# Sample-token attention scores: cached keys spread over both partition halves, with the query copy, score copy and host layout to match

A Trainium2 kernel in raw Bass, reviewed for correctness before it was run.

## The reference

~~~python
import jax, jax.numpy as jnp
from jax import lax
import numpy as np
D_MODEL = 1024
BATCH = 1
SEQ = 1024
DEPTH = 2
DEC_BATCH = 8
DEC_SEQ = 1
PAST_LEN = 1024
PAGE_SIZE = 128
N_MIXERS = 2
N_ATTN_LAYERS = (DEPTH + N_MIXERS - 1) // N_MIXERS
N_RET_LAYERS = DEPTH // N_MIXERS
ATTN_HEAD_DIM = 64
ATTN_HEADS = D_MODEL // ATTN_HEAD_DIM
ATTN_KV_HEADS = 4
WINDOW = 128
ROPE_THETA = 10000.0
RET_KEY_DIM = 256
RET_HEADS = D_MODEL // RET_KEY_DIM
RET_VALUE_DIM = 2 * RET_KEY_DIM
RET_CHUNK = 128
D_FF = 256 * ((8 * D_MODEL // 3 + 255) // 256)
CONV_WIDTH = 3
LN_EPS = 1e-5
GN_EPS = 1e-5
DEEPNORM_ALPHA = (2.0 * DEPTH) ** 0.25
DEEPNORM_BETA = (8.0 * DEPTH) ** -0.25
kernel_name = 'swa_sink_retention_convffn_step'
def layer_norm(x, g, b):
    xf = x.astype(jnp.float32)
    mu = jnp.mean(xf, axis=-1, keepdims=True)
    var = jnp.mean(jnp.square(xf - mu), axis=-1, keepdims=True)
    return ((xf - mu) * lax.rsqrt(var + LN_EPS) * g + b).astype(x.dtype)
def rope(x, pos):
    half = x.shape[-1] // 2
    inv_freq = ROPE_THETA ** (-jnp.arange(half, dtype=jnp.float32) / half)
    ang = pos.astype(jnp.float32)[:, None] * inv_freq[None, :]
    cos = jnp.cos(ang)[:, None, :]
    sin = jnp.sin(ang)[:, None, :]
    xf = x.astype(jnp.float32)
    x1, x2 = xf[..., :half], xf[..., half:]
    return jnp.concatenate([x1 * cos - x2 * sin, x2 * cos + x1 * sin], axis=-1).astype(x.dtype)
def retention_rotate(x, pos):
    d = x.shape[-1]
    angle = 1.0 / (10000.0 ** jnp.linspace(0.0, 1.0, d // 2, dtype=jnp.float32))
    ang = pos.astype(jnp.float32)[:, None] * angle[None, :]
    cos = jnp.cos(ang)[:, None, :]
    sin = jnp.sin(ang)[:, None, :]
    x1, x2 = x[..., 0::2], x[..., 1::2]
    return jnp.stack([x1 * cos - x2 * sin, x2 * cos + x1 * sin], axis=-1).reshape(x.shape)
def sink_attention(q, k, v, qpos, kpos, sinks):
    lead = q.shape[:-3]
    tq = q.shape[-3]
    group = ATTN_HEADS // ATTN_KV_HEADS
    qg = q.reshape(*lead, tq, ATTN_KV_HEADS, group, ATTN_HEAD_DIM)
    s = jnp.einsum('...qkgd,...skd->...kgqs', qg, k).astype(jnp.float32) * (ATTN_HEAD_DIM ** -0.5)
    rel = qpos[..., :, None] - kpos[..., None, :]
    valid = (kpos[..., None, :] >= 0) & (rel >= 0) & (rel <= WINDOW)
    s = jnp.where(valid[..., None, None, :, :], s, -jnp.inf)
    sink = sinks.astype(jnp.float32).reshape(ATTN_KV_HEADS, group, 1, 1)
    m = jnp.maximum(jnp.max(s, axis=-1, keepdims=True), sink)
    p = jnp.exp(s - m)
    w = p / (jnp.sum(p, axis=-1, keepdims=True) + jnp.exp(sink - m))
    o = jnp.einsum('...kgqs,...skd->...qkgd', w.astype(v.dtype), v)
    return o.reshape(*lead, tq, ATTN_HEADS, ATTN_HEAD_DIM)
def attn_project(x, w_qkv):
    b, t, _ = x.shape
    qkv = x @ w_qkv
    nq = ATTN_HEADS * ATTN_HEAD_DIM
    nkv = ATTN_KV_HEADS * ATTN_HEAD_DIM
    q = qkv[..., :nq].reshape(b, t, ATTN_HEADS, ATTN_HEAD_DIM)
    k = qkv[..., nq:nq + nkv].reshape(b, t, ATTN_KV_HEADS, ATTN_HEAD_DIM)
    v = qkv[..., nq + nkv:].reshape(b, t, ATTN_KV_HEADS, ATTN_HEAD_DIM)
    return q, k, v
def swa_prompt(x, w_qkv, sinks, w_o):
    b, t, _ = x.shape
    nb = t // WINDOW
    pos = jnp.arange(t)
    q, k, v = attn_project(x, w_qkv)
    q = rope(q, pos)
    k = rope(k, pos)
    def band(z):
        zb = z.reshape(b, nb, WINDOW, ATTN_KV_HEADS, ATTN_HEAD_DIM)
        prev = jnp.concatenate([jnp.zeros_like(zb[:, :1]), zb[:, :-1]], axis=1)
        return jnp.concatenate([prev, zb], axis=2)
    qb = q.reshape(b, nb, WINDOW, ATTN_HEADS, ATTN_HEAD_DIM)
    qpos = pos.reshape(nb, WINDOW)
    kpos = qpos[:, :1] - WINDOW + jnp.arange(2 * WINDOW)[None, :]
    o = sink_attention(qb, band(k), band(v), qpos, kpos, sinks)
    out = o.reshape(b, t, ATTN_HEADS * ATTN_HEAD_DIM) @ w_o
    return out, k[:, t - WINDOW:], v[:, t - WINDOW:]
def swa_sample(x, k_buf, v_buf, w_qkv, sinks, w_o):
    b, t, _ = x.shape
    pos = PAST_LEN + jnp.arange(t)
    q, k, v = attn_project(x, w_qkv)
    q = rope(q, pos)
    k = rope(k, pos)
    kc = jnp.concatenate([k_buf.astype(k.dtype), k], axis=1)
    vc = jnp.concatenate([v_buf.astype(v.dtype), v], axis=1)
    kpos = PAST_LEN - WINDOW + jnp.arange(WINDOW + t)
    o = sink_attention(q, kc, vc, pos, kpos, sinks)
    out = o.reshape(b, t, ATTN_HEADS * ATTN_HEAD_DIM) @ w_o
    return out, kc[:, t:], vc[:, t:]
def retention_chunkwise(q, k, v, s0, chunk):
    b, t, h, dk = q.shape
    dv = v.shape[-1]
    nc = t // chunk
    log_gamma = jnp.log(1.0 - 2.0 ** (-5.0 - jnp.arange(RET_HEADS, dtype=jnp.float32)))
    idx = jnp.arange(chunk, dtype=jnp.float32)
    rel = idx[:, None] - idx[None, :]
    decay_in = jnp.where(rel[None] >= 0, jnp.exp(log_gamma[:, None, None] * jnp.maximum(rel, 0.0)[None]), 0.0)
    q_decay = jnp.exp(log_gamma[None, :] * (idx[:, None] + 1.0))
    k_decay = jnp.exp(log_gamma[None, :] * (chunk - 1.0 - idx[:, None]))
    chunk_decay = jnp.exp(log_gamma * chunk)
    qc = jnp.moveaxis(q.reshape(b, nc, chunk, h, dk), 1, 0)
    kc = jnp.moveaxis(k.reshape(b, nc, chunk, h, dk), 1, 0)
    vc = jnp.moveaxis(v.reshape(b, nc, chunk, h, dv), 1, 0)
    def step(s, inp):
        qi, ki, vi = inp
        inner = jnp.einsum('bihd,bjhd->bhij', qi, ki) * decay_in
        o = jnp.einsum('bhij,bjhe->bihe', inner, vi)
        o = o + jnp.einsum('bihd,bhde->bihe', qi, s) * q_decay[None, :, :, None]
        s = s * chunk_decay[None, :, None, None] + jnp.einsum('bjhd,bjhe->bhde', ki * k_decay[None, :, :, None], vi)
        return s, o
    s_new, o = lax.scan(step, s0, (qc, kc, vc))
    return jnp.moveaxis(o, 0, 1).reshape(b, t, h, dv), s_new
def retention_mixer(x, s0, pos, chunk, w_in, w_o):
    b, t, _ = x.shape
    hcat = x @ w_in
    nqk = RET_HEADS * RET_KEY_DIM
    nv = RET_HEADS * RET_VALUE_DIM
    q = hcat[..., :nqk].reshape(b, t, RET_HEADS, RET_KEY_DIM).astype(jnp.float32)
    k = hcat[..., nqk:2 * nqk].reshape(b, t, RET_HEADS, RET_KEY_DIM).astype(jnp.float32)
    v = hcat[..., 2 * nqk:2 * nqk + nv].reshape(b, t, RET_HEADS, RET_VALUE_DIM).astype(jnp.float32)
    g = hcat[..., 2 * nqk + nv:].astype(jnp.float32)
    q = retention_rotate(q, pos)
    k = retention_rotate(k, pos) * (RET_KEY_DIM ** -0.5)
    o, s_new = retention_chunkwise(q, k, v, s0.astype(jnp.float32), chunk)
    mu = jnp.mean(o, axis=-1, keepdims=True)
    var = jnp.mean(jnp.square(o - mu), axis=-1, keepdims=True)
    o = ((o - mu) * lax.rsqrt(var + GN_EPS)).reshape(b, t, nv)
    out = (jax.nn.silu(g) * o).astype(x.dtype) @ w_o
    return out, s_new
def conv_ffn(x, buf, w_in, conv_w, conv_b, w_out):
    t = x.shape[1]
    u = x @ w_in
    a, g = u[..., :D_FF], u[..., D_FF:]
    ext = jnp.concatenate([buf.astype(a.dtype), a], axis=1)
    c = conv_b + ext[:, 0:t] * conv_w[0]
    for j in range(1, CONV_WIDTH):
        c = c + ext[:, j:j + t] * conv_w[j]
    h = jax.nn.silu(c) * g
    return h @ w_out, ext[:, t:]
def setup_inputs(seed: int = 0) -> dict:
    key = jax.random.key(seed)
    ks = jax.random.split(key, 20)
    def nrm(k, shape, scale):
        return jax.random.normal(k, shape, jnp.float32) * scale
    qkv_dim = (ATTN_HEADS + 2 * ATTN_KV_HEADS) * ATTN_HEAD_DIM
    ret_in_dim = 2 * RET_HEADS * RET_KEY_DIM + 2 * RET_HEADS * RET_VALUE_DIM
    return {
        'x_prompt': nrm(ks[0], (BATCH, SEQ, D_MODEL), 1.0),
        'x_sample': nrm(ks[1], (DEC_BATCH, DEC_SEQ, D_MODEL), 1.0),
        'cache_k_win': nrm(ks[2], (N_ATTN_LAYERS, DEC_BATCH, WINDOW, ATTN_KV_HEADS, ATTN_HEAD_DIM), 1.0),
        'cache_v_win': nrm(ks[3], (N_ATTN_LAYERS, DEC_BATCH, WINDOW, ATTN_KV_HEADS, ATTN_HEAD_DIM), 1.0),
        'state_ret': nrm(ks[4], (N_RET_LAYERS, DEC_BATCH, RET_HEADS, RET_KEY_DIM, RET_VALUE_DIM), 0.1),
        'state_conv': nrm(ks[5], (DEPTH, DEC_BATCH, CONV_WIDTH - 1, D_FF), 1.0),
        'attn_w_qkv': nrm(ks[6], (N_ATTN_LAYERS, D_MODEL, qkv_dim), D_MODEL ** -0.5),
        'attn_sinks': nrm(ks[7], (N_ATTN_LAYERS, ATTN_HEADS), 0.5),
        'attn_w_o': nrm(ks[8], (N_ATTN_LAYERS, ATTN_HEADS * ATTN_HEAD_DIM, D_MODEL), DEEPNORM_BETA * (ATTN_HEADS * ATTN_HEAD_DIM) ** -0.5),
        'ret_w_in': nrm(ks[9], (N_RET_LAYERS, D_MODEL, ret_in_dim), D_MODEL ** -0.5),
        'ret_w_o': nrm(ks[10], (N_RET_LAYERS, RET_HEADS * RET_VALUE_DIM, D_MODEL), DEEPNORM_BETA * (RET_HEADS * RET_VALUE_DIM) ** -0.5),
        'ffn_w_in': nrm(ks[11], (DEPTH, D_MODEL, 2 * D_FF), D_MODEL ** -0.5),
        'ffn_conv_w': nrm(ks[12], (DEPTH, CONV_WIDTH, D_FF), CONV_WIDTH ** -0.5),
        'ffn_conv_b': nrm(ks[13], (DEPTH, D_FF), 0.02),
        'ffn_w_out': nrm(ks[14], (DEPTH, D_FF, D_MODEL), DEEPNORM_BETA * D_FF ** -0.5),
        'ln_mix_g': 1.0 + nrm(ks[15], (DEPTH, D_MODEL), 0.02),
        'ln_mix_b': nrm(ks[16], (DEPTH, D_MODEL), 0.02),
        'ln_ffn_g': 1.0 + nrm(ks[17], (DEPTH, D_MODEL), 0.02),
        'ln_ffn_b': nrm(ks[18], (DEPTH, D_MODEL), 0.02),
    }
def reference(x_prompt, x_sample, cache_k_win, cache_v_win, state_ret, state_conv,
              attn_w_qkv, attn_sinks, attn_w_o, ret_w_in, ret_w_o,
              ffn_w_in, ffn_conv_w, ffn_conv_b, ffn_w_out,
              ln_mix_g, ln_mix_b, ln_ffn_g, ln_ffn_b):
    xp, xs = x_prompt, x_sample
    bp, tp = xp.shape[0], xp.shape[1]
    ts = xs.shape[1]
    pos_p = jnp.arange(tp)
    pos_s = PAST_LEN + jnp.arange(ts)
    kp_l, vp_l, ks_l, vs_l, rp_l, rs_l, cp_l, cs_l = [], [], [], [], [], [], [], []
    for i in range(DEPTH):
        j = i // N_MIXERS
        if i % N_MIXERS == 0:
            mp, kp, vp = swa_prompt(xp, attn_w_qkv[j], attn_sinks[j], attn_w_o[j])
            ms, ksm, vsm = swa_sample(xs, cache_k_win[j], cache_v_win[j], attn_w_qkv[j], attn_sinks[j], attn_w_o[j])
            kp_l.append(kp)
            vp_l.append(vp)
            ks_l.append(ksm)
            vs_l.append(vsm)
        else:
            s0 = jnp.zeros((bp, RET_HEADS, RET_KEY_DIM, RET_VALUE_DIM), jnp.float32)
            mp, rp = retention_mixer(xp, s0, pos_p, RET_CHUNK, ret_w_in[j], ret_w_o[j])
            ms, rs = retention_mixer(xs, state_ret[j], pos_s, ts, ret_w_in[j], ret_w_o[j])
            rp_l.append(rp)
            rs_l.append(rs)
        xp = layer_norm(DEEPNORM_ALPHA * xp + mp, ln_mix_g[i], ln_mix_b[i])
        xs = layer_norm(DEEPNORM_ALPHA * xs + ms, ln_mix_g[i], ln_mix_b[i])
        buf0 = jnp.zeros((bp, CONV_WIDTH - 1, D_FF), xp.dtype)
        fp, cp = conv_ffn(xp, buf0, ffn_w_in[i], ffn_conv_w[i], ffn_conv_b[i], ffn_w_out[i])
        fs, cs = conv_ffn(xs, state_conv[i], ffn_w_in[i], ffn_conv_w[i], ffn_conv_b[i], ffn_w_out[i])
        cp_l.append(cp)
        cs_l.append(cs)
        xp = layer_norm(DEEPNORM_ALPHA * xp + fp, ln_ffn_g[i], ln_ffn_b[i])
        xs = layer_norm(DEEPNORM_ALPHA * xs + fs, ln_ffn_g[i], ln_ffn_b[i])
    return (xp, xs,
            jnp.stack(kp_l), jnp.stack(vp_l), jnp.stack(rp_l), jnp.stack(cp_l),
            jnp.stack(ks_l), jnp.stack(vs_l), jnp.stack(rs_l), jnp.stack(cs_l))
_drawn_inputs = setup_inputs
def setup_inputs(seed=0):
    import zlib
    import numpy as np
    out = dict(_drawn_inputs(seed))
    spreads = {}
    factors = {'attn_sinks': 46.471, 'ffn_conv_b': 8.0}
    for name, (base, spread) in spreads.items():
        noise = np.random.default_rng([zlib.crc32(name.encode()), seed]).standard_normal(out[name].shape)
        drawn = base * np.exp(spread * noise) if base else spread * noise
        out[name] = __import__('jax').numpy.asarray(drawn.astype(out[name].dtype))
    for name, factor in factors.items():
        out[name] = (out[name] * factor).astype(out[name].dtype)
    return out
~~~

## The kernel before

This version passed the check below.

Parts that the change does not touch are left out, as marked.

~~~python
import math
import numpy as np
import concourse.bass as bass
from concourse import mybir
from contextlib import ExitStack
F32 = mybir.dt.float32
F32R = mybir.dt.float32r
ALU = mybir.AluOpType
ACT = mybir.ActivationFunctionType
AXX = mybir.AxisListType.X
P = 128
D = 1024
SEQ = 1024
NS = 8
TOK = SEQ + NS
KT = D // P
NCH = 3
CH = TOK // NCH
HD = 64
NG = 4
GH = 4
W = 128
NB = SEQ // W
RH = 4
RK = 256
RV = 512
FF = 2816
FT = FF // P
ALPHA = (2.0 * 2) ** 0.25
EPS = 1e-5
NEG = -1e30
LN_BIG = -3e38
SLAB = 1024
RAW = 3
NT = 12
BASE = 640
REGION = 165152
TOP = 229344
NI = RH * NB
BATCH = 2
TH = TOK // 2
TQ = TOK // 4
HALF = SLAB // 2
PAIRS_UP = FT - BATCH
H_PIECES = BATCH * NCH + PAIRS_UP
CONVS = 3 * H_PIECES
N_DOWN = 6
H_LOADS = N_DOWN * NCH
# ... lines 49 to 51 left out
UNIT_OF_PRODUCT = (0, 1, 3, 4, 2, 5, 6)
PRODUCT_OF_UNIT = (0, 1, 4, 2, 3, 5, 6)
SOURCE_OF_UNIT = ((0, 0), (0, 1), (1, 1), (1, 1), (0, 0), (0, 1), (1, 0))
SUM_OF_UNIT = (0, 0, 0, 1, 3, 4, 2)
PRODUCT_BANKS = ((0, 1, 3, 0, 2, 3, 0), (4, 5, 6, 4, 7, 6, 4))
# ... lines 57 to 96 left out
JOBS = job_order()
J = {key: n + 1 for n, key in enumerate(JOBS)}
# ... lines 99 to 144 left out
N_UNITS = len(UNITS)
U_LAST = N_UNITS - 4
# ... lines 147 to 153 left out
DUE = due_table()
UNIT_OF_SLAB = {}
RAW_END = {}
# ... lines 157 to 168 left out
LO_POOL, LO_NTH = lo_table()
# ... lines 170 to 183 left out
FFN_SEMS = {
# ... lines 185 to 187 left out
    "comb0": ("T", "probs", NB * NG), "comb1": ("T", "expd", NB * NG), "copied0": ("T", "heads_hi", NB * NG),
    "copied1": ("T", "pt_in", NB * NG), "hd_hi": ("T", "s_sc", NG), "hd_lo": ("T", "s_tr", NG),
}
START = {name: count for name, (_, _, count) in FFN_SEMS.items()}
# ... lines 192 to 216 left out
EV = evac_table()
# ... lines 218 to 255 left out
BANK, BEFORE = bank_table()
PAIRS = [(key[1], key[2] // 2, key[3]) for key in JOBS if key[0] == "p" and key[2] in (1, 3)]
# ... lines 258 to 280 left out
FILL = fillers()
SEMS = ("w_mean raw_in0 raw_in1 raw_in2 hi_done lo_pool lo_done jobs x_in0 x_in1 x_in2 x_in3 c_in e_in g_in x_hi x_lo yadd "
# ... lines 283 to 285 left out
ATT_SEMS = ("table_in turn_in cache_in rope_t v_in v_fp qk back t_hi t_lo score shifted small small2 expd "
            "inv probs pt pt_in heads heads_hi heads_lo kv_out win_out s_sc s_scc "
            "s_tr s_mx s_ex s_p s_pt s_ptc s_o s_of s_oh s_ol dchain").split()
RET_SEMS = ("m_in dec_in cq0 cq1 cv cg0 cg1 turned q_hi q_lo v_hi v_lo k_hi k_lo inner inn i_hi i_lo kv state out_ "
# ... lines 290 to 297 left out
LAST_SPLIT = (3, 5)
SUM_TILES = 6
# ... lines 300 to 307 left out
PIECES = ((0, W), (W, 3 * W), (3 * W, 6 * W), (6 * W, TOK))
KR, VR = 3, 6
class Kit:
    pass
def build(nc, A):
    ctx = ExitStack()
    with ctx:
        K = Kit()
        K.A = A
        K.S = {n: ctx.enter_context(nc.semaphore(n)) for n in SEMS}
        K.T = {n: ctx.enter_context(nc.semaphore("a_" + n)) for n in ATT_SEMS}
        K.R = {n: ctx.enter_context(nc.semaphore("r_" + n)) for n in RET_SEMS}
        for name, (of, old, _) in FFN_SEMS.items():
            K.S[name] = (K.S if of == "S" else K.T)[old]
        K.bank = [ctx.enter_context(nc.psum_tensor(f"bank{n}", [P, 512], F32)) for n in range(8)]
# ... lines 323 to 344 left out
        K.past = sb("past", [P, FT, 2, NS])
        K.cout = sb("cout", [P, FT * 10])
        sb = place(REGION)
        K.ab = sb("f_ab", [P, 2, 2 + TOK])
        K.cv = sb("f_cv", [P, 3, CH])
        K.v = K.cv[:, :, :].rearrange("p a n -> p (a n)")
        at_t2 = REGION + 8288 + 4128
        K.t2h = sb("x_t2h", [P, 2, 4, TH], F32R)
        K.t2l = sb("x_t2l", [P, 2, 4, TH], F32R)
        K.t1h = sb("x_t1h", [P, 4, TH], F32R)
        K.t1l = sb("x_t1l", [P, 4, TH], F32R)
        K.wm = sb("f_wm", [P, 4])
        K.lr = sb("f_lr", [P, CH])
        sb = place(at_t2 + 32 * TH)
        K.t2r = sb("x_t2r", [P, 2, 4, TH])
        sb = place(at_t2 + 80 * TH)
        K.t1r = sb("x_t1r", [P, 4, TH])
        sb = place(at_t2)
        K.ha = (sb("h_ah", [P, 4, TOK], F32R), sb("h_al", [P, 4, TOK], F32R))
        K.h0 = (sb("h_0h", [P, BATCH, TOK], F32R), sb("h_0l", [P, BATCH, TOK], F32R))
        sb = place(REGION + 49568)
        K.ms = sb("n_ms", [P, CH])
        K.sq = sb("n_sq", [P, KT, CH])
        sb = place(REGION)
        K.lsq = sb("n_lsq", [P, KT, CH])
        sb = place(REGION)
        K.hs = sb("h_in", [P, 2, 4, CH])
        at_x = BASE + 4 * SLAB * (RAW + 12)
        sb = place(at_x + 4 * KT * TOK)
        K.xr = sb("x_r", [P, 4, TOK])
        sb = place(at_x)
        K.hb = (sb("h_bh", [P, 4, TOK], F32R), sb("h_bl", [P, 4, TOK], F32R))
        K.zh = sb("zh", [P, 4, SLAB], F32R)
        K.zl = sb("zl", [P, 4, SLAB], F32R)
        K.g, K.hs0 = [], []
        for i in range(2):
            sb = place(BASE + 4 * SLAB * (RAW + 6 * i + 4))
            K.g.append(sb(f"f_g{i}", [P, TOK]))
            K.hs0.append(sb(f"h_in0{i}", [P, BATCH, CH]))
        sb = place(REGION)
        K.a_v = sb("a_v", [P, VR, HD])
        K.a_vf = sb("a_vf", [P, HD])
        K.a_vs = sb("a_vs", [NS, HD])
        K.a_qk = sb("a_qk", [P, 2, 384])
        K.a_prob = sb("a_prob", [P, 2, GH, 2 * W])
        K.a_st = sb("a_st", [P, 8, GH])
        K.a_pt = sb("a_pt", [P, 2, GH * W])
        K.a_oh = sb("a_oh", [P, 2, TOK], F32R)
        K.a_ol = sb("a_ol", [P, 2, TOK], F32R)
        K.a_sq = sb("a_sq", [HD, 5, NS])
        K.a_kc = sb("a_kc", [HD, NS, W])
        K.a_vc = sb("a_vc", [P, NS, HD])
        K.a_ss = sb("a_ss", [P, 32])
        K.a_new = sb("a_new", [32, NS + 1])
        K.a_of = sb("a_of", [P, 2, NS])
        K.a_sp = sb("a_sp", [32, W + 1])
        K.a_sst = sb("a_sst", [32, 8])
        K.a_spt = sb("a_spt", [P, 32])
        K.a_dg = sb("a_dg", [32, 32])
        K.a_pn = sb("a_pn", [NS, 32])
        K.mask = sb("mask", [P, 3 * W])
        K.sinkb = sb("sinkb", [P, NG * GH])
        K.sinkc = sb("sinkc", [32, NG])
        K.same = sb("same", [32, NS])
        K.a_t1 = sb("a_t1", [P, 2, 320])
        K.a_t2 = sb("a_t2", [P, 2, 320])
        sb("a_gap", [P, 1024])
        K.a_sm = sb("a_sm", [P, GH, 2 * W])
        K.a_qh = sb("a_qh", [P, 256], F32R)
        K.a_ql = sb("a_ql", [P, 256], F32R)
        K.a_kh = sb("a_kh", [P, KR * W], F32R)
        K.a_kl = sb("a_kl", [P, KR * W], F32R)
        K.cosT = sb("cosT", [P, NB + 1, 32])
        K.sinT = sb("sinT", [P, NB + 1, 32])
        sb = place(REGION)
        K.cosR = sb("cosR", [P, TOK])
        K.sinR = sb("sinR", [P, TOK])
        K.prod = sb("p_prod", [P, 4, CH])
        K.rot = sb("p_rot", [P, 2, 2, CH])
        K.plain = sb("p_plain", [P, 2, CH])
        K.obh = sb("r_obh", [P, 4, W], F32R)
        K.obl = sb("r_obl", [P, 4, W], F32R)
        K.ga = sb("r_ga", [P, RV])
        K.ob = K.ga[:, :].rearrange("p (a n) -> p a n", a=4)
        K.xv = sb("r_xv", [NS, RV])
        K.xu = sb("r_xu", [NS, RV])
        K.xo = sb("r_xo", [P, 4, NS])
        K.xoh = sb("r_xoh", [P, 4, NS], F32R)
        K.xol = sb("r_xol", [P, 4, NS], F32R)
        K.xs = sb("r_xs", [P, 2, NT, NS])
        K.st6 = sb("r_st6", [P, 6])
        K.st = sb("r_st", [P, 8])
        K.xst6 = sb("r_xst6", [NS, 6])
        K.xst = sb("r_xst", [NS, 8])
        K.dec = sb("r_dec", [P, 2, W + 5])
        K.state = sb("r_state", [P, 2, RV])
        K.s0 = sb("r_s0", [P, 2, 2, RV])
        K.vb = sb("r_vb", [P, RV])
        K.cxq = sb("r_cxq", [P, 2, 4, W])
        K.cxv = sb("r_cxv", [P, 4, W])
# ... lines 445 to 500 left out
def h_place(K, b):
    return K.h0 if b == 0 else K.ha if b % 2 else K.hb
def h_staged(K, n):
    b = n // NCH
# ... lines 505 to 512 left out
def tensor_engine(pe, K):
# ... lines 514 to 539 left out
    def mean(u):
# ... lines 541 to 544 left out
        after(pe, S["n_cent"], u)
        pe.matmul(b[:, 0:CH], K.ones[:, :], K.ms[:, :], start=True, stop=True).then_inc(S["n_mean"], 1)
    def var(u):
        b = bank[ln_bank(u)[1]]
# ... lines 549 to 553 left out
    def last_var():
        b = bank[ln_bank(11)[0]]
        pe.wait_ge(S["n_cent"], 12)
        pe.wait_ge(S["n_sum"], 13)
        pe.matmul(b[:, 0:CH], K.ones[:, :], K.ms[:, :], start=True, stop=False)
        for ft in range(SUM_TILES, KT):
            pe.wait_ge(S["n_sq"], 12 + ft)
            mm = pe.matmul(b[:, 0:CH], K.ones[:, :], last_square(K, ft), start=False, stop=(ft == KT - 1))
        mm.then_inc(S["n_var"], 1)
    def attention(g):
# ... lines 564 to 587 left out
        def turn(b):
            m = P if b < NB else NS
            pe.wait_ge(T["qk"], 2 * (NB + 1) * g + 2 * b + 2)
            if b >= 1:
                pe.wait_ge(T["t_lo"], (2 * NB + 1) * g + 2 * b)
            elif g == 0:
                pe.wait_ge(S["c_in"], 16)
# ... lines 595 to 597 left out
            else:
                for j in range(5):
                    t = pe.transpose(bank[2][0:HD, j * NS:(j + 1) * NS], K.a_qk[0:NS, b % 2, j * HD:(j + 1) * HD],
                                     ident[0:NS, 0:NS])
            t.then_inc(T["back"], 1)
        def scores(b):
            if b == 0 and g:
                pe.wait_ge(*freed(g, 3))
                pe.wait_ge(*freed(g, 4))
            pe.wait_ge(T["t_lo"], (2 * NB + 1) * g + 2 * b + 2)
            if b >= 1:
                pe.wait_ge(T["shifted"], GH * (NB * g + b))
            first = 0 if b else W
            for j in range(2):
                q = slice(W * j, W * j + W)
                passes = ((K.a_qh, K.a_kh), (K.a_qh, K.a_kl), (K.a_ql, K.a_kh))
                for n_pass, (qs, ks) in enumerate(passes):
                    for odd in range(2):
                        r = slice(HD * odd, HD * odd + HD)
                        blocks = ks[r, :].rearrange("p (c n) -> p c n", n=W)
                        keys = (blocks[:, 0:1, :] if b == 0 else blocks[:, 0:KR:KR - 1, :] if own_first(b)
                                else blocks[:, b % KR - 1:b % KR + 1, :])
                        out = bank[3 + odd][:, j * 256 + first:j * 256 + 256].rearrange("p (c n) -> p c n", n=W)
                        mm = pe.matmul(out, qs[r, q], keys, start=(n_pass == 0), stop=(n_pass == 2))
            mm.then_inc(T["score"], 1)
        def turn_probs(b):
            pe.wait_ge(T["probs"], NB * g + b + 1)
            if b >= 1:
                pe.wait_ge(T["pt_in"], NB * g + b)
            for t in range(0 if b else 1, 2):
                for h in range(GH):
                    for half in range(2):
                        r, at = slice(HD * half, HD * half + HD), HD * (GH * t + h)
                        mm = pe.transpose(bank[5 + half][:, at:at + HD], K.a_prob[r, b % 2, h, t * W:(t + 1) * W], ident[r, r])
            mm.then_inc(T["pt"], 1)
        def values(b):
            pe.wait_ge(T["pt_in"], NB * g + b + 1)
            if b >= 1:
                pe.wait_ge(T["heads_lo"], NB * g + b)
            first = 0 if b else 1
            for t in range(first, 2):
                for odd in range(2):
                    mm = pe.matmul(bank[7][HD * odd:HD * odd + HD, 0:2 * W], K.a_v[:, (b - t if own_first(b) else b - 1 + t) % VR, :],
                                   K.a_pt[:, t, :].rearrange("p (j h n) -> p j h n", j=2, h=2)[:, :, odd, :],
                                   start=(t == first), stop=(t == 1))
            mm.then_inc(T["heads"], 1)
        def sample_scores():
            pe.wait_ge(T["t_lo"], (2 * NB + 1) * (g + 1))
            pe.wait_ge(T["shifted"], GH * NB * (g + 1))
            pe.wait_ge(T["cache_in"], 32 * (g + 1))
            for b in range(NS):
                pe.matmul(bank[4][:, b:32:NS], K.a_kc[:, b, :], K.a_sq[:, 0:4, b], start=True, stop=True)
            pe.matmul(bank[4][0:32, 32:32 + NS], K.a_sq[:, 0:4, :], K.a_sq[:, 4, :], start=True, stop=True).then_inc(T["s_sc"], 1)
        def sample_turn():
            pe.wait_ge(T["s_scc"], 3 * g + 3)
            pe.transpose(bank[2][0:32, 0:W], K.a_ss[:, :], ident[:, :])
            pe.matmul(bank[2][0:32, W:W + 1], ident[0:32, 0:32], K.a_new[:, NS:NS + 1], start=True, stop=True)\
                .then_inc(T["s_tr"], 1)
        def sample_turn_probs():
            if g == 0:
                pe.wait_ge(T["table_in"], 16 * 5)
            pe.wait_ge(T["s_p"], g + 1)
            pe.wait_ge(T["pt_in"], NB * (g + 1))
            pe.transpose(bank[5][:, 0:32], K.a_sp[:, 0:W], ident[0:32, 0:32])
            pe.matmul(bank[6][0:NS, 0:32], K.same[:, :], K.a_dg[:, :], start=True, stop=True).then_inc(T["s_pt"], 1)
        def sample_values():
            pe.wait_ge(T["s_ptc"], 2 * g + 2)
            pe.matmul(bank[2][0:HD, 0:32], K.a_vs[:, :], K.a_pn[:, :], start=True, stop=False)
            for b in range(NS):
                mm = pe.matmul(bank[2][0:HD, b:32:NS], K.a_vc[:, b, :], K.a_spt[:, b:32:NS], start=False, stop=(b == NS - 1))
            mm.then_inc(T["s_o"], 1)
        def down(q0, q1):
            for q in range(q0, q1):
                ch, ft = divmod(q, KT)
                if q == 0:
                    wait_slab(pe, S, 5 * g + 3)
                    wait_slab(pe, S, 5 * g + 4)
                if ft == 0:
                    pe.wait_ge(T["heads_lo"], NB * g + min(NB, ((ch + 1) * CH - 1) // W + 1))
                if q == 2 * KT:
                    pe.wait_ge(T["s_ol"], g + 1)
                if last and q in (0, 1, 4):
                    pe.wait_ge(T["rope_t"], (NB + 1) * g + (NB + 1 if q == 4 else NB - 1 + q))
                if last and q == 10:
                    pe.wait_ge(S["n_cent"], 1)
                if att_before(g, q) is not None:
                    pe.wait_ge(S["yadd"], 24 * g + att_before(g, q) + 1)
                out = bank[att_bank(g, q)][:, 0:CH]
                c, f = columns(ch), slice(ft * P, (ft + 1) * P)
                accumulate(pe, out, [(wh[:, 3 + k, f], wl[:, 3 + k, f], K.a_oh[:, k, c], K.a_ol[:, k, c]) for k in range(2)])\
                    .then_inc(S["jobs"], 1)
        for t in range(NB + 1):
            project(t)
            if t >= 2:
                scores(t - 2)
            if t >= 1:
                turn(t - 1)
            if last and t == NB:
                down(4, 6)
            if t >= 4:
                values(t - 4)
            if t >= 3:
# ... lines 700 to 1014 left out
def scalar_engine(act, K):
# ... lines 1016 to 1093 left out
    def attention(g):
# ... lines 1095 to 1121 left out
        def pt_in(b):
# ... lines 1123 to 1125 left out
            for half in range(2):
                turned = K.a_pt[:, first:, :].rearrange("p t (h a n) -> p t h a n", h=GH, a=2)[:, :, :, half, :]
                a = act.activation(turned, bank[5 + half][:, GH * HD * first:].rearrange("p (t h n) -> p t h n", h=GH, n=HD),
                                   ACT.Copy)
            a.then_inc(T["pt_in"], 1)
        def heads_hi(b):
# ... lines 1132 to 1134 left out
            for h in range(2):
                r = slice(HD * h, HD * h + HD)
                a = act.activation(K.a_oh[r, :, b * W:(b + 1) * W],
                                   bank[7][r, 0:2 * W].rearrange("p (j n) -> p j n", j=2), ACT.Copy)
# ... lines 1139 to 1162 left out
        def sample_exp():
            act.wait_ge(T["s_mx"], 3 * g + 3)
            act.activation(K.a_sp[:, :], bank[2][0:32, 0:W + 1], ACT.Exp, bias=K.a_sst[:, 2:3], scale=HD ** -0.5,
                           accum_out=K.a_sst[:, 4:5])
            act.activation(K.a_sst[:, 5:6], K.a_sst[:, 3:4], ACT.Exp).then_inc(T["s_ex"], 1)
# ... lines 1168 to 1501 left out
def vector_engine(dve, K):
# ... lines 1503 to 1544 left out
        dve.tensor_tensor(sq[:, 0:2, :], sq[:, 0:2, :], sq[:, 2:4, :], ALU.add).then_inc(S["n_sum2"], 1)
    def inverse_root(u):
        b = bank[ln_bank(u)[1]]
        dve.wait_ge(S["n_std"], u + 1)
        dve.reciprocal(b[:, 0:CH], b[:, 0:CH]).then_inc(S["n_inv"], 1)
    def scale(u, halves=range(2)):
        b, c = bank[ln_bank(u)[1]], columns(u % NCH)
        dve.wait_ge(S["n_inv"], u + 1)
        for half in halves:
            k = slice(4 * half, 4 * half + 4)
            dve.tensor_tensor(y[:, k, c], y[:, k, c], b[:, 0:CH].rearrange("p (a n) -> p a n", a=1).to_broadcast([P, 4, CH]),
                              ALU.mult).then_inc(S["n_scaled"], 1)
    def normal_lo(u, halves=range(2)):
        c = columns(u % NCH)
        for half in halves:
            k = slice(4 * half, 4 * half + 4)
            dve.wait_ge(S["n_hi"], 2 * u + half + 1)
            dve.tensor_tensor(xl[:, k, c], y[:, k, c], xh[:, k, c].bitcast(F32), ALU.subtract).then_inc(S["n_lo"], 1)
    def x_lo(n):
        at, to = PIECES[n]
        dve.wait_ge(S["x_hi"], n + 1)
        dve.tensor_tensor(xl[:, :, at:to], y[:, :, at:to], xh[:, :, at:to].bitcast(F32), ALU.subtract).then_inc(S["x_lo"], 1)
    def attention(g):
        last = g == NG - 1
        def rope(b):
            m = P if b < NB else NS
            if b < NB:
                dve.wait_ge(T["v_in"], NB * g + b + 1)
            if b >= NB - 1:
                dve.wait_ge(T["v_fp"], 2 * g + b - NB + 2)
            after(dve, T["qk"], 2 * (NB + 1) * g + (2 * (b - 1) if b >= 2 else 0))
            src = bank[b % 2][0:m, 0:320].rearrange("m (h a n) -> m h a n", h=5, a=2)
            a1 = K.a_t1[0:m, b % 2, :].rearrange("m (h a n) -> m h a n", h=5, a=2)
            a2 = K.a_t2[0:m, b % 2, :].rearrange("m (h a n) -> m h a n", h=5, a=2)
            cs = K.cosT[0:m, b:b + 1, :].rearrange("m (a c) n -> m a c n", a=1)
            sn = K.sinT[0:m, b, :].rearrange("m (a n) -> m a n", a=1)
            dve.tensor_tensor(a1, src, cs.to_broadcast([m, 5, 2, 32]), ALU.mult)
            dve.tensor_tensor(a2[:, :, 1, :], src[:, :, 0, :], sn.to_broadcast([m, 5, 32]), ALU.mult)
            dve.scalar_tensor_tensor(a2[:, :, 0, :], src[:, :, 1, :], -1.0, sn.to_broadcast([m, 5, 32]),
                                     ALU.mult, ALU.mult).then_inc(T["rope_t"], 1)
        def t_lo(b):
            if b < NB:
                dve.wait_ge(T["t_hi"], 2 * (NB * g + b) + 2)
                dve.tensor_tensor(K.a_ql[:, :], bank[2][:, 0:256], K.a_qh[:, :].bitcast(F32), ALU.subtract).then_inc(T["t_lo"], 1)
                kk = slice(b % KR * W, (b % KR + 1) * W)
                dve.tensor_tensor(K.a_kl[:, kk], bank[2][:, 256:384], K.a_kh[:, kk].bitcast(F32), ALU.subtract)\
                   .then_inc(T["t_lo"], 1)
            else:
                dve.wait_ge(T["back"], (NB + 1) * (g + 1))
                dve.tensor_copy(K.a_sq[:, :, :], bank[2][0:HD, 0:5 * NS].rearrange("p (a n) -> p a n", a=5))\
                   .then_inc(T["t_lo"], 1)
        def shift(b):
            dve.wait_ge(T["score"], NB * g + b + 1)
            if (g, b) == (0, 0):
                dve.wait_ge(T["table_in"], 16 * 5)
            after(dve, T["expd"], NB * g + b)
            k0 = 0 if b else W
            m0 = W if own_first(b) else 0
            st = K.a_st
            for h in range(GH):
                dve.tensor_tensor_reduce(out=K.a_sm[:, h, k0:], in0=bank[3 + h % 2][:, (h // 2) * 256 + k0:(h // 2) * 256 + 256],
                                         in1=K.mask[:, m0 + k0:m0 + 2 * W], scale=HD ** -0.5, scalar=LN_BIG, op0=ALU.add,
                                         op1=ALU.max, accum_out=st[:, 0, h:h + 1]).then_inc(T["shifted"], 1)
            dve.wait_ge(T["shifted"], GH * (NB * g + b + 1))
            sk = K.sinkb[:, g * GH:(g + 1) * GH]
            dve.tensor_tensor(st[:, 1, :], st[:, 0, :], sk, ALU.max).then_inc(T["small"], 1)
            dve.wait_ge(T["small"], 3 * (NB * g + b) + 1)
            dve.tensor_scalar(st[:, 2, :], st[:, 1, :], -1.0, None, ALU.mult).then_inc(T["small"], 1)
            dve.tensor_tensor(st[:, 3, :], sk, st[:, 1, :], ALU.subtract).then_inc(T["small"], 1)
        def inverse(b):
            dve.wait_ge(T["expd"], NB * g + b + 1)
            after(dve, T["probs"], NB * g + b)
            dve.tensor_tensor(K.a_st[:, 6, :], K.a_st[:, 4, :], K.a_st[:, 5, :], ALU.add).then_inc(T["small2"], 1)
            dve.wait_ge(T["small2"], NB * g + b + 1)
            dve.reciprocal(K.a_st[:, 7, :], K.a_st[:, 6, :]).then_inc(T["inv"], 1)
        def heads_lo(b):
            dve.wait_ge(T["heads_hi"], NB * g + b + 1)
            for h in range(2):
                r = slice(HD * h, HD * h + HD)
                a = dve.tensor_tensor(K.a_ol[r, :, b * W:(b + 1) * W],
                                      bank[7][r, 0:2 * W].rearrange("p (j n) -> p j n", j=2),
                                      K.a_oh[r, :, b * W:(b + 1) * W].bitcast(F32), ALU.subtract)
            a.then_inc(T["heads_lo"], 1)
        def sample_copy():
            dve.wait_ge(T["s_sc"], g + 1)
            dve.tensor_copy(K.a_ss[:, :], bank[4][:, 0:32]).then_inc(T["s_scc"], 1)
            dve.tensor_tensor(K.a_new[:, 0:NS], bank[4][0:32, 32:32 + NS], K.same[:, :], ALU.mult).then_inc(T["s_scc"], 1)
            dve.wait_ge(T["s_scc"], 3 * g + 2)
            dve.reduce_sum(K.a_new[:, NS:NS + 1], K.a_new[:, 0:NS], AXX).then_inc(T["s_scc"], 1)
        def sample_shift():
            sst, skc = K.a_sst, K.sinkc[:, g:g + 1]
            dve.wait_ge(T["s_tr"], g + 1)
            dve.reduce_max(sst[:, 0:1], bank[2][0:32, 0:W + 1], AXX).then_inc(T["dchain"], 1)
            dve.wait_ge(T["dchain"], 4 * g + 1)
            dve.tensor_scalar(sst[:, 1:2], sst[:, 0:1], HD ** -0.5, skc, ALU.mult, ALU.max).then_inc(T["s_mx"], 1)
            dve.wait_ge(T["s_mx"], 3 * g + 1)
            dve.tensor_scalar(sst[:, 2:3], sst[:, 1:2], -1.0, None, ALU.mult).then_inc(T["s_mx"], 1)
            dve.tensor_tensor(sst[:, 3:4], skc, sst[:, 1:2], ALU.subtract).then_inc(T["s_mx"], 1)
        def sample_probs():
            sst = K.a_sst
            dve.wait_ge(T["s_ex"], g + 1)
            dve.tensor_tensor(sst[:, 6:7], sst[:, 4:5], sst[:, 5:6], ALU.add).then_inc(T["dchain"], 1)
            dve.wait_ge(T["dchain"], 4 * g + 2)
            dve.reciprocal(sst[:, 7:8], sst[:, 6:7]).then_inc(T["dchain"], 1)
            dve.wait_ge(T["dchain"], 4 * g + 3)
            dve.tensor_scalar(K.a_sp[:, :], K.a_sp[:, :], sst[:, 7:8], None, ALU.mult).then_inc(T["dchain"], 1)
            dve.wait_ge(T["dchain"], 4 * g + 4)
            dve.tensor_scalar(K.a_dg[:, :], ident[0:32, 0:32], K.a_sp[:, W:W + 1], None, ALU.mult).then_inc(T["s_p"], 1)
        def sample_probs_copy():
            dve.wait_ge(T["s_pt"], g + 1)
            dve.tensor_copy(K.a_spt[:, :], bank[5][:, 0:32]).then_inc(T["s_ptc"], 1)
            dve.tensor_copy(K.a_pn[:, :], bank[6][0:NS, 0:32]).then_inc(T["s_ptc"], 1)
        def sample_heads_split():
            dve.wait_ge(T["s_of"], 2 * g + 2)
            dve.tensor_copy(K.a_oh[:, :, SEQ:TOK], K.a_of[:, :, :]).then_inc(T["s_oh"], 1)
            dve.wait_ge(T["s_oh"], g + 1)
            dve.tensor_tensor(K.a_ol[:, :, SEQ:TOK], K.a_of[:, :, :], K.a_oh[:, :, SEQ:TOK].bitcast(F32), ALU.subtract)\
               .then_inc(T["s_ol"], 1)
        def sample_heads():
            dve.wait_ge(T["s_o"], g + 1)
            for h in range(2):
                dve.tensor_copy(K.a_of[HD * h:HD * h + HD, :, :],
                                bank[2][0:HD, 0:32].rearrange("p (j h b) -> p h j b", j=2, h=2)[:, h, :, :]).then_inc(T["s_of"], 1)
        def add_y(q0, q1):
            for q in range(q0, q1):
                add(("ao", g, q))
        for t in range(NB + 1):
            if t >= 3:
                inverse(t - 3)
            rope(t)
            if t >= 2:
                shift(t - 2)
            if t >= 1:
                t_lo(t - 1)
            if g == 0 and t < 2:
                x_lo(2 + t)
# ... lines 1681 to 1688 left out
        if last:
            inverse(NB - 2)
            add_y(6, 8)
            t_lo(NB)
            heads_lo(NB - 3)
            shift(NB - 1)
# ... lines 1695 to 1720 left out
            return
        t_lo(NB)
        add_y(0, 2)
        inverse(NB - 2)
# ... lines 1725 to 1744 left out
    def conv(L, t, ch):
# ... lines 1746 to 1752 left out
        if i >= 3:
            dve.wait_ge(S[f"hb{i % 3}"], START[f"hb{i % 3}"] + 16 * (2 * L + 1))
        x = dve.tensor_scalar(v[:, 0:m], a[:, c0:c0 + m], tap(t, 0), tap(t, 3), ALU.mult, ALU.add)
        if m < CH:
# ... lines 1757 to 1782 left out
    def pair_conv(L, t, step):
        n = CONVS * L + 3 * pair_piece(t)
        a, v, m = K.ab[:, t % 2, :], K.v, SEQ
        if step == 0:
            for sub in range(2):
                dve.wait_ge(S[f"comb{sub}"], START[f"comb{sub}"] + 4 * pair_index(L, t) + 2)
            if t == BATCH:
                for i in range(3):
                    dve.wait_ge(S[f"hb{i}"], START[f"hb{i}"] + 32 * (L + 1))
            dve.tensor_scalar(v[:, 0:m], a[:, 0:m], tap(t, 0), tap(t, 3), ALU.mult, ALU.add)
            dve.tensor_scalar(v[:, m:TOK], K.past[:, t, 0, :], tap(t, 0), tap(t, 3), ALU.mult, ALU.add).then_inc(S["conv"], 1)
# ... lines 1794 to 2191 left out
def pool_engine(pool, K):
    S, T, R = K.S, K.T, K.R
# ... lines 2194 to 2197 left out
    def attention(g):
        def key(q):
            return "ao", g, q
        def add_rope(b):
# ... lines 2202 to 2208 left out
            def twice(t):
                return t[0:m, b % 2, 256:320].rearrange("m (a n) -> m a n", a=1).to_broadcast([m, 2, HD])
            pool.tensor_tensor(K.a_qk[0:m, b % 2, 256:384].rearrange("m (a n) -> m a n", a=2), twice(K.a_t1), twice(K.a_t2),
                               ALU.add).then_inc(T["qk"], 1)
# ... lines 2213 to 2354 left out
def sync_engine(sp, K):
    A, S, T, R = K.A, K.S, K.T, K.R
# ... lines 2357 to 2372 left out
    def piece_out(L, t, ch):
        i = up_piece(t, ch)
        sp.wait_ge(S["gate"], H_PIECES * L + i + 1)
        sp.dma_start(A["scr_h"][L * FT + t][:, columns(ch)], K.cv[:, i % 3, :]).then_inc(S[f"hb{i % 3}"], 16)
    def pair_out(L, t):
        sp.wait_ge(S["gate"], H_PIECES * L + pair_piece(t) + 1)
        sp.dma_start(A["scr_h"][L * FT + t], K.g[t % 2][:, :]).then_inc(S[f"hp{t % 2}"], 16)
    def h_in(L, n):
        b, ch = divmod(n, NCH)
        t0, t1 = down_tiles(b)
        if b == 0:
            for i in range(3):
                sp.wait_ge(S[f"hb{i}"], START[f"hb{i}"] + 32 * (L + 1))
        else:
            for e in range(2):
# ... lines 2388 to 2416 left out
    def caches(g):
        after(sp, T["s_o"], g)
        kcg = A["kcache"][g]
        sp.dma_start(K.a_kc[:, :, :], kcg).then_inc(T["cache_in"], 16)
        sp.dma_start(K.a_vc[:, :, :], A["vcache"][g]).then_inc(T["cache_in"], 16)
    def chunk(h, part, n):
# ... lines 2423 to 2592 left out
def tables():
    f = np.float32
    pos = np.concatenate([np.arange(SEQ), np.full(NS, SEQ)]).astype(f)
    half = HD // 2
    inv = (f(10000.0) ** (-np.arange(half, dtype=f) / f(half))).astype(f)
    ang = (np.concatenate([np.arange(SEQ), np.full(P, SEQ)]).astype(f)[:, None] * inv[None, :]).astype(f)
    def by_block(t):
        return np.ascontiguousarray(t.astype(f).reshape(NB + 1, P, half).transpose(1, 0, 2))
    ca = np.cos(ang.astype(np.float64))
    sa = np.sin(ang.astype(np.float64))
# ... lines 2603 to 2620 left out
    return {
# ... lines 2622 to 2624 left out
        "same": np.tile(eye, (GH, 1)),
        "m8": np.repeat(eye[None], P, axis=0),
    }
def kernel(**inputs):
    import concourse.bacc as bacc
    from concourse.bass_utils import run_bass_kernel_spmd
    a = {n: np.asarray(v) for n, v in inputs.items()}
    def up_slabs(w, starts):
        return [w[:, s:s + P].reshape(KT, P, P).transpose(1, 0, 2).reshape(P, SLAB) for s in starts]
    qkv, wo = a["attn_w_qkv"][0], a["attn_w_o"][0]
    rin, ro = a["ret_w_in"][0], a["ret_w_o"][0]
    slabs = []
    for g in range(NG):
        cols = np.concatenate([qkv[:, g * 256:(g + 1) * 256], qkv[:, D + g * HD:D + (g + 1) * HD],
                               qkv[:, D + 256 + g * HD:D + 256 + (g + 1) * HD]], axis=1)
        slabs += up_slabs(cols, (0, P, 2 * P))
        slabs += [wo[g * 256:g * 256 + P], wo[g * 256 + P:(g + 1) * 256]]
    def ffn(layer):
        wi, wo_ = a["ffn_w_in"][layer], a["ffn_w_out"][layer]
        out = []
        for t in range(FT):
            out += up_slabs(wi, (t * P, FF + t * P))
        for b in range(N_DOWN):
            t0, t1 = down_tiles(b)
            rows = wo_[t0 * P:t1 * P]
            if layer == 1 and b == N_DOWN - 1:
                out += [rows[k * P:(k + 1) * P] for k in range(4)]
            elif b == 0:
                parts = rows.reshape(BATCH, P, 2, 2, 2 * P)
                out += [parts[:, :, i].transpose(1, 2, 0, 3).reshape(P, SLAB) for i in range(2)]
            else:
                parts = rows.reshape(4, P, 4, 2, P)
                out += [parts[:, :, i].transpose(1, 2, 0, 3).reshape(P, SLAB) for i in range(4)]
        return out
    slabs += ffn(0)
    for h in range(RH):
        for part in range(2):
            w = rin[:, part * D + h * RK:part * D + (h + 1) * RK]
            slabs += up_slabs(w[:, 0::2], (0,)) + up_slabs(w[:, 1::2], (0,))
        for part in range(2):
            s = 2 * D + part * RH * RV + h * RV
            slabs += up_slabs(rin, range(s, s + RV, P))
    for h in range(RH):
        rows = ro[h * RV:(h + 1) * RV].reshape(4, P, 4, 2 * P)
        slabs += [rows[:, :, j].transpose(1, 0, 2).reshape(P, SLAB) for j in range(4)]
    slabs += ffn(1)
    def tiles(v, n):
        return np.moveaxis(v.reshape(v.shape[:-1] + (n, P)), -1, 0)
    x = np.concatenate([a["x_prompt"][0], a["x_sample"][:, 0]], axis=0)
    taps = np.concatenate([a["ffn_conv_w"], a["ffn_conv_b"][:, None]], axis=1)
    ins = {
        "w": np.stack(slabs),
        "x": x.T.reshape(KT, P, TOK).transpose(1, 0, 2),
        "kcache": a["cache_k_win"][0].transpose(2, 3, 0, 1),
        "vcache": a["cache_v_win"][0].transpose(2, 1, 0, 3),
        "kcache_rows": a["cache_k_win"][0],
        "vcache_rows": a["cache_v_win"][0],
        "sinkb": np.repeat(a["attn_sinks"], P, axis=0),
        "sinkc": np.repeat(a["attn_sinks"][0].reshape(NG, GH).T, NS, axis=0),
        "state_in": a["state_ret"][0].reshape(NS, RH, P, 2, RV),
        "past": np.stack([a["state_conv"][n].transpose(2, 1, 0).reshape(FT, P, 2, NS).transpose(1, 0, 2, 3) for n in range(2)]),
        "taps": np.stack([tiles(taps[n], FT).transpose(0, 2, 1).reshape(P, FT * 4) for n in range(2)]),
        "ln_mix": np.stack([tiles(np.stack([a["ln_mix_g"][n], a["ln_mix_b"][n]]), KT) for n in range(2)]),
        "ln_ffn": np.stack([tiles(np.stack([a["ln_ffn_g"][n], a["ln_ffn_b"][n]]), KT) for n in range(2)]),
        **tables(),
    }
    ins = {n: np.ascontiguousarray(v) for n, v in ins.items()}
    outs = {
        "y": (P, KT, TOK), "kwin_p": (W, NG, HD), "vwin_p": (W, NG, HD), "kwin_s": (NS, W, NG, HD),
        "vwin_s": (NS, W, NG, HD), "state_p": (RH, P, 2, RV), "state_s": (NS, RH, P, 2, RV),
        "conv_rows": (2, P, FT * 10), "conv_past": (2, P, FT, NS),
    }
    nc = bacc.Bacc("TRN2", target_bir_lowering=False, num_devices=1, dynamic_dma_scratch_size=512)
    A = {n: nc.dram_tensor("in_" + n, v.shape, F32, kind="ExternalInput").ap() for n, v in ins.items()}
    A |= {n: nc.dram_tensor("out_" + n, s, F32, kind="ExternalOutput").ap() for n, s in outs.items()}
    A["scr"] = nc.dram_tensor("scratch_qkvg", (12 * RH, P, TOK), F32, kind="Internal").ap()
    A["scr_h"] = nc.dram_tensor("scratch_h", (2 * FT, P, TOK), F32, kind="Internal").ap()
    A["scr_v"] = nc.dram_tensor("scratch_rows", (RH, NS, RV), F32, kind="Internal").ap()
    A["scr_oh"] = nc.dram_tensor("scratch_heads_hi", (16, P, TOK), F32, kind="Internal").ap()
    A["scr_ol"] = nc.dram_tensor("scratch_heads_lo", (16, P, TOK), F32, kind="Internal").ap()
    build(nc, A)
    r = run_bass_kernel_spmd(nc, [{"in_" + n: v for n, v in ins.items()}], core_ids=[0]).results[0]
    r = {n: np.asarray(r["out_" + n]) for n in outs}
    yt = r["y"].transpose(1, 0, 2).reshape(D, TOK).T
    rows = r["conv_rows"].reshape(2, P, FT, 10).transpose(0, 3, 2, 1).reshape(2, 10, FF)
    past = r["conv_past"].transpose(0, 3, 2, 1).reshape(2, NS, FF)
    return (np.ascontiguousarray(yt[:SEQ])[None], np.ascontiguousarray(yt[SEQ:])[:, None],
            r["kwin_p"][None, None], r["vwin_p"][None, None],
            r["state_p"].reshape(1, 1, RH, RK, RV),
            np.ascontiguousarray(rows[:, None, 0:2]),
            r["kwin_s"][None], r["vwin_s"][None],
            r["state_s"].reshape(1, NS, RH, RK, RV),
            np.stack([past, rows[:, 2:]], axis=2))
~~~

## The change

The cached keys of the eight sample sequences used only 64 partitions, because the head dimension is 64. The change stores sequences 0 to 3 on partitions 0–63 and sequences 4 to 7 on partitions 64–127, which halves `a_kc` per partition and lets the load reach all 128 partitions. The turned query is copied into both halves of `a_sq`, so the score matmuls alternate between two row tiles of the PE and can overlap. The lower half writes bank 4 and the upper half writes bank 2, and `sample_copy` merges the two banks into `a_ss`.

~~~diff
--- before.py
+++ after.py
@@ -390,10 +390,10 @@
         K.a_st = sb("a_st", [P, 8, GH])
         K.a_pt = sb("a_pt", [P, 2, GH * W])
         K.a_oh = sb("a_oh", [P, 2, TOK], F32R)
         K.a_ol = sb("a_ol", [P, 2, TOK], F32R)
-        K.a_sq = sb("a_sq", [HD, 5, NS])
-        K.a_kc = sb("a_kc", [HD, NS, W])
+        K.a_sq = sb("a_sq", [P, 5, NS])
+        K.a_kc = sb("a_kc", [P, NS // 2, W])
         K.a_vc = sb("a_vc", [P, NS, HD])
         K.a_ss = sb("a_ss", [P, 32])
         K.a_new = sb("a_new", [32, NS + 1])
         K.a_of = sb("a_of", [P, 2, NS])
@@ -644,11 +644,14 @@
         def sample_scores():
             pe.wait_ge(T["t_lo"], (2 * NB + 1) * (g + 1))
             pe.wait_ge(T["shifted"], GH * NB * (g + 1))
             pe.wait_ge(T["cache_in"], 32 * (g + 1))
-            for b in range(NS):
-                pe.matmul(bank[4][:, b:32:NS], K.a_kc[:, b, :], K.a_sq[:, 0:4, b], start=True, stop=True)
-            pe.matmul(bank[4][0:32, 32:32 + NS], K.a_sq[:, 0:4, :], K.a_sq[:, 4, :], start=True, stop=True).then_inc(T["s_sc"], 1)
+            for i in range(NS // 2):
+                for half in range(2):
+                    r, b = slice(HD * half, HD * half + HD), NS // 2 * half + i
+                    pe.matmul(bank[2 if half else 4][:, b:32:NS], K.a_kc[r, i, :], K.a_sq[r, 0:4, b], start=True, stop=True)
+            pe.matmul(bank[4][0:32, 32:32 + NS], K.a_sq[0:HD, 0:4, :], K.a_sq[0:HD, 4, :], start=True, stop=True)\
+                .then_inc(T["s_sc"], 1)
         def sample_turn():
             pe.wait_ge(T["s_scc"], 3 * g + 3)
             pe.transpose(bank[2][0:32, 0:W], K.a_ss[:, :], ident[:, :])
             pe.matmul(bank[2][0:32, W:W + 1], ident[0:32, 0:32], K.a_new[:, NS:NS + 1], start=True, stop=True)\
@@ -1590,10 +1593,12 @@
                 dve.tensor_tensor(K.a_kl[:, kk], bank[2][:, 256:384], K.a_kh[:, kk].bitcast(F32), ALU.subtract)\
                    .then_inc(T["t_lo"], 1)
             else:
                 dve.wait_ge(T["back"], (NB + 1) * (g + 1))
-                dve.tensor_copy(K.a_sq[:, :, :], bank[2][0:HD, 0:5 * NS].rearrange("p (a n) -> p a n", a=5))\
-                   .then_inc(T["t_lo"], 1)
+                for half in range(2):
+                    a = dve.tensor_copy(K.a_sq[HD * half:HD * half + HD, :, :],
+                                        bank[2][0:HD, 0:5 * NS].rearrange("p (a n) -> p a n", a=5))
+                a.then_inc(T["t_lo"], 1)
         def shift(b):
             dve.wait_ge(T["score"], NB * g + b + 1)
             if (g, b) == (0, 0):
                 dve.wait_ge(T["table_in"], 16 * 5)
@@ -1626,9 +1631,13 @@
                                       K.a_oh[r, :, b * W:(b + 1) * W].bitcast(F32), ALU.subtract)
             a.then_inc(T["heads_lo"], 1)
         def sample_copy():
             dve.wait_ge(T["s_sc"], g + 1)
-            dve.tensor_copy(K.a_ss[:, :], bank[4][:, 0:32]).then_inc(T["s_scc"], 1)
+            for half in range(2):
+                hb = slice(NS // 2 * half, NS // 2 * half + NS // 2)
+                a = dve.tensor_copy(K.a_ss[:, :].rearrange("p (h b) -> p h b", b=NS)[:, :, hb],
+                                    bank[2 if half else 4][:, 0:32].rearrange("p (h b) -> p h b", b=NS)[:, :, hb])
+            a.then_inc(T["s_scc"], 1)
             dve.tensor_tensor(K.a_new[:, 0:NS], bank[4][0:32, 32:32 + NS], K.same[:, :], ALU.mult).then_inc(T["s_scc"], 1)
             dve.wait_ge(T["s_scc"], 3 * g + 2)
             dve.reduce_sum(K.a_new[:, NS:NS + 1], K.a_new[:, 0:NS], AXX).then_inc(T["s_scc"], 1)
         def sample_shift():
@@ -2674,9 +2683,10 @@
     taps = np.concatenate([a["ffn_conv_w"], a["ffn_conv_b"][:, None]], axis=1)
     ins = {
         "w": np.stack(slabs),
         "x": x.T.reshape(KT, P, TOK).transpose(1, 0, 2),
-        "kcache": a["cache_k_win"][0].transpose(2, 3, 0, 1),
+        "kcache": a["cache_k_win"][0].transpose(2, 0, 3, 1).reshape(NG, 2, NS // 2, HD, W).transpose(0, 1, 3, 2, 4)
+        .reshape(NG, P, NS // 2, W),
         "vcache": a["cache_v_win"][0].transpose(2, 1, 0, 3),
         "kcache_rows": a["cache_k_win"][0],
         "vcache_rows": a["cache_v_win"][0],
         "sinkb": np.repeat(a["attn_sinks"], P, axis=0),
~~~

## The check

The check is the build for the chip, then a run in the instruction-level simulator with its race detector on. The run must end, and the outputs must be finite and agree with the reference within bounds. The ways it can end:

A. it passes
B. a data race: two accesses to the same memory (SBUF, PSUM or DRAM) that nothing orders, a PSUM bank conflict among them
C. a semaphore race: a wait that different increments can meet, or an increment or clear that is not ordered with a wait and can change what the wait sees
D. deadlock or hang: instructions wait on each other for ever, whether the build finds the cycle, the simulator stops, or the run times out
E. NaN or inf turns up in an output or on the way
F. wrong values: finite, but they differ from the reference by more than the check allows
G. a read of memory that was never written or still holds another tile's data, or an access out of bounds
H. the build refuses the kernel: no space, an operand or instruction that the hardware rules do not allow, or a check of the builder such as low-precision accumulation
I. the chip stops the program with an error

## The review, before the run

**Bank 2, the new tenant.** Before the scores it holds the output of `turn(NB)`, which `t_lo(NB)` reads. `sample_scores` waits `T["t_lo"] >= (2*NB+1)*(g+1)`. Per group that is 2·8 increments for the blocks plus one for `t_lo(NB)`. The increment moved to the second of two copies, so the count stays 17 and both reads of bank 2 are covered. `heads_lo` already signals a pair of writes from its last instruction. ScalarE's reads of bank 2 for blocks below `NB` precede `t_lo`, which waits `t_hi`.

Afterwards `sample_turn` overwrites bank 2, but only after `s_scc >= 3*g+3`. Both score copies precede the first of those three increments. `turn(0)` of a later group shows no `freed` wait for bank 2, while `scores(0)` waits for banks 3 and 4. That suggests the output projection stays off bank 2, but `att_bank` and `ln_bank` are not shown.

**Row tiles and banks.** The Trainium skill's PSUM page says different row tiles must not write one bank at the same time. Rows 0–63 write only bank 4 here, including the final new-key matmul from `a_sq[0:HD]`. Rows 64–127 write only bank 2. Earlier `scores` wrote bank 4 from rows 64–127, but `shifted >= GH*NB*(g+1)` closes that. The one `s_sc` increment on the last matmul covers both banks, as `score` already does for banks 3 and 4.

**Accumulation bits.** Every score matmul has `start=True, stop=True` and nothing accumulates. Clearing bits leaves earlier columns' data, as in the old eight-matmul sequence.

**Indices.** Half 0 takes b = i and half 1 takes b = 4+i, writing columns b, b+8, b+16, b+24. `sample_copy` views 32 columns as (4, 8) and takes b 0–3 from bank 4 and 4–7 from bank 2. All 32 columns of `a_ss` are filled, and none comes from an unwritten column.

**Host layout.** `transpose(2,0,3,1)` gives [g, b, d, w], the reshape gives [g, half, i, d, w], and the second transpose gives [g, half, d, i, w]. Partition is 64·half + d, which matches `K.a_kc[r, i, :]`.

**Legality.** Copying PSUM partitions 0–63 to SBUF 64–127 already happens in `sample_heads`. fp32 operands based at partition 64 already appear in `turn_probs`. Stationary and moving operands share their base partitions.

**Reuse across groups.** The cache DMA waits `s_o >= g`, which follows the previous group's score reads on PE. `cache_in` remains two DMAs, 32 per group.

**SBUF placement, the least trusted place.** `a_kc` shrinks from 4096 to 2048 bytes, so everything after it moves down 2048. By raw sizes, `a_sm` moves from about REGION+52376 to 50328. `n_ms` occupies 49568–50944 and `n_sq` 50944–61952. `n_ms` used to lie wholly inside `a_gap`; now its last 616 bytes overlap `a_sm`.

The first layer norm starts inside the last group, since `q == 10` waits `n_cent` 1. A write of `ms` before the last exponential had read `a_sm` would race.

The old `sq[:, 0:4]` (50944–56448) already overlapped `a_sm` from 52376. The visible `sq[:, 0:2, :] += sq[:, 2:4, :]` step uses those tiles. If the mean is built by that tree, its first stage must already follow the last `expd`, and `ms` comes later still.

The newly overlapped `a_qh` and `a_ql` die with `scores(NB-1)`, earlier than `a_sm`. `sinT` now ends near 61848 and overlaps the last square tile, but its last reader `rope(NB)` precedes `add_y(6, 8)` and hence the mean. The remaining doubt is a sum that writes `ms` directly and early, in code not shown.

**Numerics.** The products and the contraction are unchanged.

Chances: A 77%, B 14%, C 1%, D 1%, E 1%, F 3%, G 1%, H 2%, I 0%.

Forecast: A.

## The result

The version failed with a data race.

~~~text
RaceCondition: Single-core race (core 0)
WRITE(n_ms_77) without proper synchronization with prior op WRITE(a_sm_117) which is DVE instruction #762, but this WRITE is only synchronized with DVE instructions through #761.
Prior Instruction I-28583 : DVE TENSOR_TENSOR_REDUCE_ADD_MAX wait:S[a_expd]>=30 out=[dt.float32@a_sm_117_set:[[1024, 128], [1, 256]], dt.float32@a_st_95_set:[[32, 128], [1, 1]]] in=[dt.float32@bank3_set:[[512, 128], [1, 256]], dt.float32@mask_110_set+128:[[384, 128], [1, 256]], -300000000000000000000000000000000000000, 0.125] isa_opcode=174 verify=True op_name=TENSOR_TENSOR_REDUCE_ADD_MAX rd1_en=True subdim=0 shape=CustomDveShape.TTSS imm2=0.0 row=1 perf_max=0 stateful=False 
Current Instruction I-33836 :  PL TensorTensor wait:S[yadd]>=74 out=[dt.float32@n_ms_77_set:[[344, 128], [1, 344]]] in=[dt.float32@y_54_set:[[8256, 128], [1, 344]], dt.float32@y_54_set+1032:[[8256, 128], [1, 344]]] op=AluOpType.add  update:S[n_acc]++1
~~~

## The repair

A later version passed the same check. Against the failing version:

~~~diff
--- before.py
+++ after.py
@@ -402,19 +402,19 @@
         K.a_spt = sb("a_spt", [P, 32])
         K.a_dg = sb("a_dg", [32, 32])
         K.a_pn = sb("a_pn", [NS, 32])
         K.mask = sb("mask", [P, 3 * W])
         K.sinkb = sb("sinkb", [P, NG * GH])
         K.sinkc = sb("sinkc", [32, NG])
         K.same = sb("same", [32, NS])
         K.a_t1 = sb("a_t1", [P, 2, 320])
         K.a_t2 = sb("a_t2", [P, 2, 320])
-        sb("a_gap", [P, 1024])
+        sb("a_gap", [P, 1536])
         K.a_sm = sb("a_sm", [P, GH, 2 * W])
         K.a_qh = sb("a_qh", [P, 256], F32R)
         K.a_ql = sb("a_ql", [P, 256], F32R)
         K.a_kh = sb("a_kh", [P, KR * W], F32R)
         K.a_kl = sb("a_kl", [P, KR * W], F32R)
         K.cosT = sb("cosT", [P, NB + 1, 32])
         K.sinT = sb("sinT", [P, NB + 1, 32])
         sb = place(REGION)
         K.cosR = sb("cosR", [P, TOK])
~~~

## Why

**The fault.** `K.a_kc = sb("a_kc", [P, NS // 2, W])` takes 2048 bytes per partition instead of 4096. The attention buffers are packed one after another from `REGION`, so every later buffer moved down by 2048 bytes. The layer-norm buffers did not move, because they start at the fixed address `REGION + 49568`.

By raw sizes, `a_sm` began at `REGION` + 52376 before the change and begins at + 50328 after it. `K.ms` is 344 floats wide and occupies 49568 to 50944. It used to lie wholly inside `sb("a_gap", [P, 1024])`. Now its last 616 bytes are the first 154 columns of head 0 in `a_sm`. The allocator is not shown; if it pads each tensor to 32 bytes, `a_sm` starts 72 bytes higher in both versions and the overlap remains.

**The two writes.** The prior instruction is `shift`'s `tensor_tensor_reduce`. Its wait on `a_expd` for 30 matches `NB * g + b` only at g = 3, b = 6. Its output starts at offset 0 of `a_sm` and it reads `bank3`, so it is head 0.

The current instruction is a Pool add of two `y` tiles, at offsets 0 and 1032 and 344 columns wide, straight into `n_ms`. Its wait is `yadd` >= 74. The PE code counts 24 of these per group, so 74 is 72 plus the additions for q = 0 and 1 of the last group. By this wait, the Pool engine can start the first layer norm's sum once two tiles of chunk 0 are ready.

**Why nothing orders them.** The products for q = 0 and 1 wait for `heads_lo` of three blocks of the last group, and for `rope_t` 34 and 35. None of that includes `shift(6)`. In the vector engine's loop at t = 8 the order is `inverse(5)`, `rope(8)`, `shift(6)`. The tool says the Pool write is ordered only after DVE instruction #761, and #762 is the `shift(6)` write. That fits an order reaching `rope(8)` and stopping just before `shift(6)`, though the wait that supplies it is in lines left out. In the old layout the missing order did no harm, because the two buffers shared no bytes.

**The repair.** The one changed line is `sb("a_gap", [P, 1536])`. The extra 512 floats are exactly the 2048 bytes that `a_kc` gave up. `a_sm` and everything after it return to their old addresses, and the gap runs from about + 46232 to + 52376. It again covers `n_ms` and also the first tile of `n_sq`, which ends at 52320.

This is a cure: the two buffers are apart again, so this pair needs no order. It adds no semaphore. The space that the smaller `a_kc` saved goes into the gap. The rest of the change is untouched in the repaired version, which passed. The two row tiles, the use of bank 2, the split copies and the host layout were therefore not at fault.

**Not settled.** The tool's message names one pair. Whether `shift(7)`, ScalarE's reads of `a_sm`, or other overlaps made by the 2048-byte move would also have been reported is not run.

## On a chip

The overlap is real memory, and the Trainium skill's architecture page calls unsynchronised access to the same memory by two engines a real hazard. If the Pool sum landed after `shift` had written head 0 and before the exponential had read it, it would spoil masked scores; if a `shift` write landed on a sum still in use, the layer norm's mean would be wrong. Whether a chip's timing would bring either about is not shown by any run.

## The review in hindsight

The review found the overlap, 616 bytes of `n_ms` inside `a_sm` by raw sizes, said a write of `ms` before the last exponential had read `a_sm` would race, and gave B 14%. It then talked itself out of it: "If the mean is built by that tree, its first stage must already follow the last `expd`, and `ms` comes later still."

That the mean came from the `sq` tree was a condition that nothing shown established. The visible step increments `n_sum2`, and nothing printed ties it to the mean; `mean(u)` multiplies `K.ms` directly. The Pool code that fills `ms` is left out, so the direct sum could not be read, and the review did name it as the remaining doubt.

Two printed facts should have tilted the odds. `a_gap` is never assigned to a name, so its only effect is spacing. It had covered `n_ms` and the first square tile, the latter with 56 bytes to spare by raw sizes. Also, the waits in `down` for q = 0 and 1 let the first tiles of chunk 0 finish without `shift(6)`, so an early writer was possible. With the old separation gone and no printed wait to replace it, the doubt was open, and B was the better forecast.

## What to carry to other kernels

When a buffer in a packed layout shrinks or grows, recompute the address of everything after it and compare with every buffer placed at a fixed address over the same region. An unnamed spacer may mean that two phases overlap in time and stay safe by distance; check what it separates, and resize it with the buffers before it. For each new overlap, find the waits that order each access of the later phase after every use in the earlier one, on every engine that touches the bytes, and treat it as a race until they are found.
